# A change to a kernel

A Trainium2 kernel in raw Bass. Each change is traced through the code before it is run; then its result is given, and at the end why.

## The inputs

From the reference program:

~~~python
D_MODEL = 1024
BATCH = 1
SEQ = 256
DEPTH = 2
GRID_W = 64
CTX_LEN = 256
MLA_HEADS = 8
QK_NOPE = 64
QK_ROPE = 32
V_DIM = 64
Q_LORA = 256
KV_LORA = 128
Q_BLOCK = 128
ROPE_BASE = 10000.0
ATTN_SCALE = (QK_NOPE + QK_ROPE) ** -0.5
ATTN_W = MLA_HEADS * V_DIM
POOL_WINDOWS = (2, 4, 8, 16)
POOL_GROUPS = 4
POOL_W = D_MODEL // 2
POOL_GC = POOL_W // POOL_GROUPS
IN_W = Q_LORA + KV_LORA + QK_ROPE + POOL_W
IN_SPLITS = (Q_LORA, Q_LORA + KV_LORA, Q_LORA + KV_LORA + QK_ROPE)
MIX_W = ATTN_W + POOL_W
FNET_GROUPS = 4
FNET_GC = D_MODEL // FNET_GROUPS
D_FF_DENSE = 2816
N_EXPERTS = 8
TOP_K = 2
D_FF_EXPERT = 3584
N_EVEN = (DEPTH + 1) // 2
N_ODD = DEPTH // 2
EPS = 1e-6
kernel_name = "hybrid_mla_pool_fnet_moe_prefix_dit"
_drawn_inputs = setup_inputs
def setup_inputs(seed: int = 0) -> dict:
    key = jax.random.key(seed)
    ks = iter(jax.random.split(key, 32))
    D = D_MODEL
    HQ = MLA_HEADS * (QK_NOPE + QK_ROPE)
    HKV = MLA_HEADS * (QK_NOPE + V_DIM)
    def nrm(shape, scale):
        return jax.random.normal(next(ks), shape, jnp.float32) * scale
    return {
        "x": nrm((BATCH, SEQ, D), 1.0),
        "c": nrm((BATCH, D), 1.0),
        "ctx": nrm((BATCH, CTX_LEN, D), 1.0),
        "c_ctx": nrm((D,), 1.0),
        "ada_w": nrm((DEPTH, D, 6 * D), 0.5 * D ** -0.5),
        "ada_b": nrm((DEPTH, 6 * D), 0.02),
        "norm_mix_g": 1.0 + nrm((DEPTH, D), 0.02),
        "norm_ffn_g": 1.0 + nrm((DEPTH, D), 0.02),
        "mix_in_w": nrm((N_EVEN, D, IN_W), D ** -0.5),
        "cq_norm_g": 1.0 + nrm((N_EVEN, Q_LORA), 0.02),
        "ckv_norm_g": 1.0 + nrm((N_EVEN, KV_LORA), 0.02),
        "w_uq": nrm((N_EVEN, Q_LORA, HQ), Q_LORA ** -0.5),
        "w_ukv": nrm((N_EVEN, KV_LORA, HKV), KV_LORA ** -0.5),
        "pool_w": nrm((N_EVEN, POOL_GROUPS, POOL_GC, POOL_GC), POOL_GC ** -0.5),
        "pool_scale": 1.0 + nrm((N_EVEN, POOL_W), 0.02),
        "mix_out_w": nrm((N_EVEN, MIX_W, D), MIX_W ** -0.5),
        "ffn_w1": nrm((N_EVEN, D, D_FF_DENSE), D ** -0.5),
        "ffn_w3": nrm((N_EVEN, D, D_FF_DENSE), D ** -0.5),
        "ffn_w2": nrm((N_EVEN, D_FF_DENSE, D), D_FF_DENSE ** -0.5),
        "fnet_out_w": nrm((N_ODD, D, D), D ** -0.5),
        "router_w": nrm((N_ODD, D, N_EXPERTS), D ** -0.5),
        "moe_w1": nrm((N_ODD, N_EXPERTS, D, D_FF_EXPERT), D ** -0.5),
        "moe_w3": nrm((N_ODD, N_EXPERTS, D, D_FF_EXPERT), D ** -0.5),
        "moe_w2": nrm((N_ODD, N_EXPERTS, D_FF_EXPERT, D), D_FF_EXPERT ** -0.5),
        "final_g": 1.0 + nrm((D,), 0.02),
    }
def setup_inputs(seed=0):
    import zlib
    import numpy as np
    out = dict(_drawn_inputs(seed))
    spreads = {}
    factors = {'ctx': 4.238,
     'norm_mix_g': 6.921,
     'norm_ffn_g': 4.216,
     'cq_norm_g': 8.0,
     'ckv_norm_g': 8.0,
     'pool_scale': 6.458,
     'final_g': 2.851}
    for name, (base, spread) in spreads.items():
        noise = np.random.default_rng([zlib.crc32(name.encode()), seed]).standard_normal(out[name].shape)
        drawn = base * np.exp(spread * noise) if base else spread * noise
        out[name] = __import__('jax').numpy.asarray(drawn.astype(out[name].dtype))
    for name, factor in factors.items():
        out[name] = (out[name] * factor).astype(out[name].dtype)
    return out
~~~

## The kernel

This version passes the check below. Parts that the changes do not touch are left out, as marked.

~~~python
import math
from contextlib import ExitStack
import numpy as np
import concourse.bass as bass
from concourse import mybir
F32 = mybir.dt.float32
F32R = mybir.dt.float32r
I32 = mybir.dt.int32
ALU = mybir.AluOpType
ACT = mybir.ActivationFunctionType
AX_X = mybir.AxisListType.X
P = 128
D = 1024
KD = D // P
T = 256
# ... lines 16 to 18 left out
HEADS, NOPE, ROPE, VD = 8, 64, 32, 64
QK = NOPE + ROPE
Q_LORA, KV_LORA = 256, 128
WINDOWS = (2, 4, 8, 16)
NG = 4
GC = D // NG
F_DENSE, F_EXPERT, EXPERTS = 2816, 3584, 8
PAIR = 2 * P
GROUPS = F_DENSE // PAIR
# ... lines 28 to 31 left out
CAP = 96
MAX_ROUNDS = -(-T // CAP)
TABLE = EXPERTS * (MAX_ROUNDS + 1)
UNIT = KD * 512
UNIT_SLOTS = 3
PIECE = 2048
PIECE_SLOTS = 14
RING = PIECE_SLOTS * PIECE
SCRATCH = UNIT_SLOTS * UNIT
ADA_UNITS = 6 * D // 512
# ... lines 42 to 47 stand in the diff
_at = 0
for _name, _n in (("mix_g", 16), ("ffn_g", 16), ("final_g", 8), ("cq_g", 2), ("ckv_g", 1), ("pool_scale", 4),
                  ("ada_b", 96), ("cond", 16)):
# ... lines 51 to 55 left out
for _name, _n in (("ident", P), ("mean", P), ("before", P), ("rot", QK), ("iota8", 2 * EXPERTS),
                  ("iota", CAP), ("edge", NG * 2 * PAD), ("eps", 1)):
# ... lines 58 to 60 left out
def dense_pieces():
    order = []
    for g in range(GROUPS):
        order += [("w1", g), ("w3", g)] + ([("w2", g - 1)] if g else [])
    return order + [("w2", GROUPS - 1)]
# ... lines 66 to 70 left out
DENSE = dense_pieces()
EXPERT = expert_pieces()
PIECES = len(EXPERT)
DENSE_UNITS = -(-len(DENSE) // 2)
ADA_DENSE = {0: (0, 1), 2: (2,), 4: (3,)}
def constants():
# ... lines 77 to 112 left out
    dft = np.concatenate([chan, row], axis=1).astype(np.float32)
    return con, rope, dft
def build(nc, vec_d, con_d, rope_d, x_d, ctx_d, ada_d, mixa_d, mixb_d, attn_d, mixout_d, ffn_d,
          dft_d, fnet_d, router_d, moe_d, out_d):
    ctx = ExitStack()
    with ctx:
        def sb(name, cols, dt=F32):
            return ctx.enter_context(nc.sbuf_tensor(name, [P, cols], dt))
        def sem(name):
            return ctx.enter_context(nc.semaphore(name))
        ring = sb("ring", RING)
        split = sb("split", 6 * PIECE + 2 * KD * CAP + 2 * 4 * CAP, F32R)
# ... lines 125 to 134 left out
        bank = [ctx.enter_context(nc.psum_tensor(f"bank{b}", [P, 512], F32)) for b in range(8)]
        def view(t, at, *dims):
            n = int(np.prod(dims))
            v = t[:, at:at + n]
            if len(dims) == 2:
                return v.rearrange("p (a b) -> p a b", a=dims[0])
            if len(dims) == 3:
                return v.rearrange("p (a b c) -> p a b c", a=dims[0], b=dims[1])
            return v
# ... lines 144 to 149 left out
        scratch = SCRATCH
        square = view(ring, scratch, KD, TA)
        keys = view(ring, scratch, HEADS, TA)
        h_all = view(ring, scratch + 4096, KD, TA)
        values = view(ring, scratch + 4096, 4, HEADS * VD)
        probs = view(ring, scratch + 6144, 4, TA)
        ctxT = view(ring, scratch + 8192, KD, TC)
        queries = view(ring, scratch + 8192, HEADS, T)
        lora_sq = view(ring, scratch + 10240, 2, 512)
        rope_tmp = view(ring, scratch + 10240, 512)
        probsT = view(ring, scratch + 10240, 2, 4, T)
        mixed = view(ring, scratch + 12288, KD, T)
        pool0 = view(ring, scratch + 12288, NG, PADDED)
        cqT = view(ring, scratch + 14336, 2, T)
        ckvT = view(ring, scratch + 14848, TA)
        krT = view(ring, scratch + 15360, TA)
        ada_rows = view(ring, scratch + 15872, 512)
        square_l = view(ring, scratch, KD, T)
# ... lines 168 to 175 stand in the diff
        pool_w = view(work, 2560, NG, P)
        pool1 = view(work, 3072, NG, PADDED)
        pool2 = view(work, 3072 + NG * PADDED, NG, PADDED)
# ... lines 179 to 189 left out
        gate_at = view(work, 4800, 2, TABLE)
        assert TABLE == 32 and 3072 + 2 * NG * PADDED == 5248
        high_d = view(split, 0, SPLITS_DENSE, PIECE)
# ... lines 193 to 200 stand in the diff
            return ap.bitcast(F32)
        vec_in, con_in, x_in, ctx_in = sem("vec_in"), sem("con_in"), sem("x_in"), sem("ctx_in")
        attn_in, rope_in, router_in = sem("attn_in"), sem("rope_in"), sem("router_in")
        unit_in = [sem(f"unit_in{i}") for i in range(UNIT_SLOTS)]
        unit_free = [sem(f"unit_free{i}") for i in range(UNIT_SLOTS)]
        piece_in = [sem(f"piece_in{i}") for i in range(PIECE_SLOTS)]
        scratch_free = sem("scratch_free")
        cond_ready = sem("cond_ready")
        rows_ready, rows_taken, ada_ready, ada_taken = (
            sem("rows_ready"), sem("rows_taken"), sem("ada_ready"), sem("ada_taken"))
        rows_zero = sem("rows_zero")
        h_high, h_low = sem("h_high"), sem("h_low")
        squared, mean_ready, root_ready = sem("squared"), sem("mean_ready"), sem("root_ready")
# ... lines 214 to 225 left out
        pv_ready, pv_taken = sem("pv_ready"), sem("pv_taken")
        pool_ready, pool_taken = sem("pool_ready"), sem("pool_taken")
        proj_ready, residual = sem("proj_ready"), sem("residual")
# ... lines 229 to 236 stand in the diff
            sem("gap_ready"), sem("odds_ready"), sem("mask_ready"), sem("rank_ready"), sem("loops_ready"))
        pick_ready, gathered, x_high, x_low = sem("pick_ready"), sem("gathered"), sem("x_high"), sem("x_low")
        e_high, e_low, e_used = sem("e_high"), sem("e_low"), sem("e_used")
# ... lines 240 to 248 left out
        units, first_unit = [], {}
        def add(name, src, cols):
            first_unit.setdefault(name, len(units))
            units.append((src, cols))
        def add_ada(part):
            for u in range(4):
                add(f"ada{part}_{u}", ada_d[part // PARTS, 4 * (part % PARTS) + u], UNIT)
        for part in range(1):
            add_ada(part)
        add("mixa", mixa_d, KD * 512)
        add("mixb", mixb_d, KD * 416)
        for part in (1, 2, 3):
            add_ada(part)
        for n in range(2):
            add("mixout", mixout_d[n], KD * 512)
        for n in range(DENSE_UNITS):
            m = min(2, len(DENSE) - 2 * n)
            if n in ADA_DENSE:
                for u in ADA_DENSE[n]:
                    add(f"ada4_{u}", ada_d[1, 4 + u], UNIT)
            add(f"ffn{n}", ffn_d[n][:, 0:m * PIECE], m * PIECE)
        for u in range(2):
            add(f"ada5_{u}", ada_d[1, 8 + u], UNIT)
        add("dft", dft_d, 4 * 512)
        for n in range(2):
            add("fnet", fnet_d[n], KD * 512)
        for u in range(2, 4):
            add(f"ada5_{u}", ada_d[1, 8 + u], UNIT)
        unit_uses = [len(range(s, len(units), UNIT_SLOTS)) for s in range(UNIT_SLOTS)]
        def unit_slot(n):
            return n % UNIT_SLOTS
        def unit_wait(eng, n):
            eng.wait_ge(unit_in[unit_slot(n)], 16 * (n // UNIT_SLOTS + 1))
        def rows_of(run):
            return rstd[:, T:TA] if run == 6 else ada_rows[:, 0:P * len(RUNS[run][1])]
        def piece_view(n):
# ... lines 285 to 293 stand in the diff
        RUNS = [(part, (0, 1, 2, 3), 6, 7) for part in range(4)] + [(4, (0, 1, 2, 3), 2, 3), (5, (0, 1), 0, 1), (5, (2, 3), 7, 7)]
        RUN_OF = {(part, u): n for n, (part, us, _, _) in enumerate(RUNS) for u in us}
        PREP = [("kr", 0)] + [("q", p) for p in range(4)] + [(kind, p) for p in range(4) for kind in ("rot", "k")] \
            + [("v", p) for p in range(4)]
        PREP_BY = ["act" if kind in ("q", "k", "v") else "dve" for kind, _ in PREP]
# ... lines 299 to 309 left out
        def _(sp):
            def unit_load(n):
                src, cols = units[n]
                s = unit_slot(n)
# ... lines 314 to 319 stand in the diff
            sp.dma_start(ctxT, ctx_d).then_inc(ctx_in, 16)
            for n in range(first_unit["mixb"] + 1):
                unit_load(n)
# ... lines 323 to 358 stand in the diff
            rounds = sp.value_load(loops[0:1, 1:2], min_val=1, max_val=MAX_ROUNDS)
            with sp.If(rounds > 1):
                with sp.Fori(1, rounds) as r:
                    with sp.Fori(0, EXPERTS) as e:
                        expert_loads(e, EXPERTS * r + e)
            sp.wait_ge(out_ready, KD)
            sp.dma_start(out_d, view(ring, 0, KD * T)).then_inc(stored, 16)
            sp.wait_ge(stored, 16)
        @block.gpsimd
        def _(pool):
# ... lines 369 to 386 left out
            for g, w in enumerate(WINDOWS):
                at = (pool1 if g % 2 == 0 else pool2)[:, g, PAD - w // 2:PAD - w // 2 + T]
# ... lines 389 to 392 left out
                nc.gpsimd.tensor_tensor(at, at, pool0[:, g, PAD:PAD + T], ALU.subtract).then_inc(pooled, 1)
        @block.scalar
        def _(act):
# ... lines 396 to 403 left out
            def root(stage, source):
                act.wait_ge(mean_ready, stage + 1)
                nc.scalar.activation(rstd[:, 0:source.shape[-1]], source, ACT.Sqrt, bias=C("eps")).then_inc(root_ready, 1)
# ... lines 407 to 412 left out
            def adac(layer, part, k, who=0):
                at = 96 * layer + 2 * (KD * part + k) + who
# ... lines 415 to 422 left out
            for n in range(2):
                act.wait_ge(mixa_ready, n + 1)
                nc.scalar.activation(pool0[:, 2 * n:2 * n + 2, PAD:PAD + T],
                                     bank[1 + n][:, :].rearrange("p (a b) -> p a b", a=2), ACT.Copy).then_inc(mixa_taken, 1)
# ... lines 427 to 434 left out
            for n, (kind, p) in enumerate(PREP):
# ... lines 436 to 439 left out
                if kind == "q":
                    nc.scalar.activation(queries[0:QK, 2 * p:2 * p + 2, :],
                                         b[0:QK, :].rearrange("p (a b) -> p a b", a=2), ACT.Copy).then_inc(prep_act, 1)
                elif kind == "k":
                    nc.scalar.activation(keys[0:NOPE, 2 * p, :], b[0:NOPE, :], ACT.Copy)
                    nc.scalar.activation(keys[0:NOPE, 2 * p + 1, :], b[NOPE:P, :], ACT.Copy).then_inc(prep_act, 1)
                else:
                    nc.scalar.activation(values[:, p, :], b[:, :], ACT.Copy).then_inc(prep_act, 1)
                if (kind, p) == ("q", 3):
                    act.wait_ge(kr_roped, 1)
                    for hd in range(HEADS):
                        nc.scalar.activation(keys[NOPE:QK, hd, :], krT[NOPE:QK, :], ACT.Copy).then_inc(kr_spread, 1)
            act.wait_ge(pooled, NG)
            def turn_probs(n):
# ... lines 454 to 457 left out
                nc.scalar.activation(probsT[:, hd % 2, :, q * P:(q + 1) * P],
                                     bank[3 + n % 2][:, :].rearrange("p (a b) -> p a b", a=4), ACT.Copy).then_inc(probsT_taken, 1)
# ... lines 460 to 468 left out
                turn_probs(n)
            for g in range(NG):
# ... lines 471 to 476 stand in the diff
                    nc.scalar.activation(square_l[:, k, :], x[:, k, :], ACT.Square).then_inc(squared, 1)
            squares(0)
# ... lines 479 to 483 left out
            for q in range(len(DENSE)):
                if q % 2 == 0:
                    unit_wait(act, first_unit[f"ffn{q // 2}"])
                if q >= SPLITS_DENSE:
                    act.wait_ge(used, q - SPLITS_DENSE + 1)
                nc.scalar.activation(high_d[:, q % SPLITS_DENSE, :], piece_view(q), ACT.Copy).then_inc(high_ready, 1)
# ... lines 490 to 496 left out
                if done >= 0 and DENSE[done][0] == "w3":
# ... lines 498 to 501 left out
                    nc.scalar.activation(hidden_parts[g % 2][:, 0], hidden_tmp, ACT.Copy).then_inc(hidden_high, 1)
            squares(KD)
# ... lines 504 to 521 stand in the diff
            shifts(32, h, [(0, lambda k: adac(1, 3, k))])
            act.wait_ge(logits_ready, 1)
            nc.scalar.activation(logits_e, bank[4][0:EXPERTS, 0:T], ACT.Copy).then_inc(logits_taken, 1)
# ... lines 525 to 530 stand in the diff
                act.wait_ge(gathered, i + 1)
                for n in range(2):
                    ins = nc.scalar.activation(x_parts[:, 0, 4 * n:4 * n + 4, :],
                                               bank[5 + n][:, 0:4 * CAP].rearrange("p (a b) -> p a b", a=4), ACT.Copy)
                ins.then_inc(x_high, 1)
            def take_y(done):
                act.wait_ge(e_used, PIECES * done)
                nc.scalar.activation(y_tok[:, 0:512], bank[2][0:CAP, :], ACT.Copy).then_inc(y_act, 1)
            def hidden_top(i, b):
                act.wait_ge(e_turned, BLOCKS * i + (b + 1))
                if b > 0:
                    act.wait_ge(e_used, PIECES * i + (EXPERT.index(("w2", b - 1, 1)) + 1))
                nc.scalar.activation(hidden_e_parts[:, 0], bank[4][:, 0:4 * CAP].rearrange("p (a b) -> p a b", a=4),
                                     ACT.Copy).then_inc(e_hidden_high, 1)
            def expert(i):
                first = isinstance(i, int)
                for q in range(PIECES):
                    if not (first and q < SPLITS):
                        act.wait_ge(e_used, PIECES * i + (q - SPLITS + 1))
                        make_high(i, q)
                    if q == 2 and not first:
                        take_y(i)
                    done = EXPERT[q - SPLITS] if q >= SPLITS else None
# ... lines 554 to 562 left out
                    if q == 28:
                        act.wait_ge(spread_turned, i + 1)
                        nc.scalar.activation(spread, bank[7][0:CAP, 0:T], ACT.Copy).then_inc(spread_taken, 1)
# ... lines 566 to 577 left out
        def _(dve):
# ... lines 579 to 583 left out
            def modulation(slot, name, lo, layer, part, who=0):
                at = 96 * layer + 2 * KD * part + who
                scale = ada[:, at:at + 2 * KD - who].rearrange("p (a b) -> p a b", b=2)[:, :, 0] if who == 0 else \
                    ada[:, at - 1:at - 1 + 2 * KD].rearrange("p (a b) -> p a b", b=2)[:, :, 1]
                link(nc.vector.scalar_tensor_tensor(out=moda[:, slot * KD:(slot + 1) * KD], in0=scale, scalar=1.0,
                                                    in1=V(name)[:, lo:lo + KD], op0=ALU.add, op1=ALU.mult))
# ... lines 590 to 595 left out
            def take_ada(run):
                dve.wait_ge(ada_ready, run + 1)
                part, us, _, b = RUNS[run]
                at, n = 96 * (part // PARTS) + 32 * (part % PARTS) + 8 * us[0], 8 * len(us)
                turned = bank[b][:, 0:16 * n].rearrange("p (a b) -> p a b", b=32)
                for who in range(2):
                    out = ada[:, at:at + n].rearrange("p (a b) -> p a b", b=2)[:, :, who]
                    ins = nc.vector.tensor_tensor(out, turned[:, :, who], V("ada_b")[:, at // 2:(at + n) // 2], ALU.add)
# ... lines 604 to 607 left out
                link(nc.vector.reciprocal(rstd[:, 0:n], rstd[:, 0:n]))
            def scale(source, target, slot, lo=0):
                for k in range(KD):
# ... lines 611 to 616 stand in the diff
                        dve.wait_ge(proj_ready, 4 * n + k // 2 + 1)
                    at = 96 * layer + 2 * (KD * part + k)
                    nc.vector.scalar_tensor_tensor(out=x[:, k, :], in0=bank[banks[k // 2]][:, (k % 2) * T:(k % 2) * T + T],
                                                   scalar=ada[:, at:at + 1], in1=x[:, k, :],
                                                   op0=ALU.mult, op1=ALU.add).then_inc(residual, 1)
            dve.wait_ge(vec_in, 16)
            reciprocal(0, TA)
            for k in range(KD):
                for n, source in enumerate((x, ctxT)):
                    nc.vector.tensor_tensor(h_all[:, k, n * T:(n + 1) * T], source[:, k, :],
# ... lines 627 to 677 left out
            def attended(hd):
                dve.wait_ge(pv_ready, hd + 1)
                if hd == 0:
                    dve.wait_ge(pooled, NG)
                lo = (hd % 2) * VD
                nc.vector.tensor_copy(mixed[lo:lo + VD, hd // 2, :], bank[5][lo:lo + VD, 0:T]).then_inc(pv_taken, 1)
# ... lines 684 to 711 left out
            for k in range(KD):
                dve.wait_ge(h_high, k + 1)
                at = 2 * (KD * 3 + k)
                nc.vector.scalar_tensor_tensor(out=h_parts[:, 1, k, :], in0=h[:, k, :], scalar=ada[:, at:at + 1],
                                               in1=plain(h_parts[:, 0, k, :]), op0=ALU.add, op1=ALU.subtract).then_inc(h_low, 1)
            for q in range(len(DENSE)):
                coming = q - SPLITS_DENSE
                if coming >= 0 and DENSE[coming][0] == "w3":
# ... lines 720 to 722 left out
                    if g >= 1:
                        dve.wait_ge(hidden_high, g)
                        dve.wait_ge(hidden_low, g)
# ... lines 726 to 729 left out
                nc.vector.tensor_tensor(low_d[:, q % SPLITS_DENSE, :], piece_view(q), plain(high_d[:, q % SPLITS_DENSE, :]),
                                        ALU.subtract).then_inc(low_ready, 1)
                if q % 2 or q == len(DENSE) - 1:
                    u = first_unit[f"ffn{q // 2}"]
                    dve.wait_ge(low_ready, q + 1)
                    dve.sem_inc(unit_free[unit_slot(u)], 1)
                if coming >= 0 and DENSE[coming][0] == "w3":
                    dve.wait_ge(hidden_high, g + 1)
                    nc.vector.tensor_tensor(hidden_parts[g % 2][:, 1], hidden_tmp, plain(hidden_parts[g % 2][:, 0]),
                                            ALU.subtract).then_inc(hidden_low, 1)
# ... lines 740 to 744 left out
            add_projected(None, FFN_BANKS, 0, 5)
            reciprocal(2, T)
            scale(x, h, 3)
# ... lines 748 to 766 stand in the diff
            take_rows(6)
            dve.wait_ge(logits_turned, 1)
            def cols(at, n):
                return small[:, at:at + n]
            def eights(at):
                return cols(at, 16).rearrange("p (a b) -> p a b", a=2)
            def one(at):
                return cols(at, 2).rearrange("p (a b) -> p a b", a=2)
# ... lines 775 to 779 left out
            for hot, top in ((hot1, top1), (hot2, top2)):
# ... lines 781 to 787 left out
                if hot is hot1:
# ... lines 789 to 792 left out
            nc.vector.tensor_tensor(cols(64, 2), top2[:, :, 0], top1[:, :, 0], ALU.subtract).then_inc(gap_ready, 1)
# ... lines 794 to 838 left out
            def take_y(done):
                dve.wait_ge(e_used, PIECES * done)
                nc.vector.tensor_copy(y_tok[:, 512:1024], bank[3][0:CAP, :]).then_inc(y_dve, 1)
            def add_part(pair, last_turn=False):
                for k in (2 * pair, 2 * pair + 1):
                    at = 96 + 2 * (KD * 5 + k)
                    ins = nc.vector.scalar_tensor_tensor(out=x[:, k, :], in0=bank[5 + pair % 3][:, (k % 2) * T:(k % 2) * T + T],
                                                   scalar=ada[:, at:at + 1], in1=x[:, k, :],
# ... lines 847 to 851 left out
            def hidden_rest(i, b):
                dve.wait_ge(e_hidden_high, BLOCKS * i + (b + 1))
                nc.vector.tensor_tensor(hidden_e_parts[:, 1], bank[4][:, 0:4 * CAP].rearrange("p (a b) -> p a b", a=4),
                                        plain(hidden_e_parts[:, 0]), ALU.subtract).then_inc(e_hidden_low, 1)
            def expert(i):
                first = isinstance(i, int)
                for q in range(PIECES):
                    done = EXPERT[q - SPLITS] if q >= SPLITS else None
                    if done and done[0] == "w3" and done[2] == 1:
                        b = done[1]
                        dve.wait_ge(e_gate, BLOCKS * i + (b + 1))
                        dve.wait_ge(e_used, PIECES * i + (q - SPLITS + 1))
# ... lines 864 to 870 stand in the diff
                    if q == hidden_at(0):
                        hidden_rest(i, 0)
                    if done and done[0] == "w2" and done[2] == 1 and done[1] + 1 < BLOCKS:
                        hidden_rest(i, done[1] + 1)
                    if not first and q in (9, 11, 13, 15):
# ... lines 876 to 901 left out
        def _(pe):
            mm = nc.tensor.matmul
# ... lines 904 to 906 left out
            def ada_unit(part, u):
                n, run = first_unit[f"ada{part}_{u}"], RUN_OF[part, u]
                unit_wait(pe, n)
# ... lines 910 to 917 left out
                pe.wait_ge(ada_done, 4 * part + u + 1)
                pe.sem_inc(unit_free[unit_slot(n)], 1)
                if u == RUNS[run][1][-1]:
                    pe.sem_inc(rows_ready, 1)
            def ada_turn(run):
# ... lines 923 to 925 left out
                rows = rows_of(run)
                for n in range(len(RUNS[run][1])):
                    last = nc.tensor.transpose(bank[RUNS[run][3]][:, n * P:(n + 1) * P], rows[:, n * P:(n + 1) * P], C("ident"))
                last.then_inc(ada_ready, 1)
            def mean(stage, before, source, out):
                for k in range(KD):
                    if stage:
                        pe.wait_ge(squared, before + k + 1)
                    last = mm(out, C("mean"), source[:, k, :], start=(k == 0), stop=(k == KD - 1))
                last.then_inc(mean_ready, 1)
            def project(name, source, banks, ready_sem):
                for n in range(2):
                    u = first_unit[name] + n
                    unit_wait(pe, u)
                    w = unit(u, 512)
                    for j in range(4):
                        c = 4 * n + j
                        for k in range(KD):
                            last = mm(bank[banks[c // 2]][:, (c % 2) * T:(c % 2) * T + T], w[:, k, j * P:(j + 1) * P],
                                      source[:, k, :], start=(k == 0), stop=(k == KD - 1))
                        if c % 2:
                            last.then_inc(ready_sem, 1)
# ... lines 948 to 953 stand in the diff
            ada_unit(0, 0)
            pe.wait_ge(squared, 2)
# ... lines 956 to 959 left out
            u = first_unit["mixa"]
            unit_wait(pe, u)
            w = unit(u, 512)
            for c in range(4):
                for k in range(KD):
                    if c == 0:
                        pe.wait_ge(h_latent, k + 1)
                    last = mm(bank[1 + c // 2][:, (c % 2) * T:(c % 2) * T + T], w[:, k, c * P:(c + 1) * P],
# ... lines 968 to 971 left out
            pe.sem_inc(unit_free[unit_slot(u)], 1)
            u = first_unit["mixb"]
            unit_wait(pe, u)
# ... lines 975 to 988 left out
            pe.sem_inc(unit_free[unit_slot(u)], 1)
# ... lines 990 to 994 left out
            mm(bank[1][:, :], C("mean"), lora_sq[:, 1, :], start=True, stop=True).then_inc(lora_mean, 1)
# ... lines 996 to 1038 left out
            def attend(hd):
# ... lines 1040 to 1042 left out
                lo = (hd % 2) * VD
# ... lines 1044 to 1067 left out
            pe.wait_ge(pooled, NG)
# ... lines 1069 to 1074 left out
            pe.wait_ge(pool_taken, NG)
# ... lines 1076 to 1080 left out
            for q, (kind, g) in enumerate(DENSE):
                high, low = (view(split, n * PIECE + (q % SPLITS_DENSE) * PIECE, PIECE) for n in (0, SPLITS_DENSE))
                pe.wait_ge(high_ready, q + 1)
                if kind == "w2":
                    pe.wait_ge(hidden_low, g + 1)
# ... lines 1086 to 1089 left out
                for n, (w, right) in enumerate(((high, 0), (high, 1), (low, 0))):
                    if n == 2:
                        pe.wait_ge(low_ready, q + 1)
                    if kind == "w2":
                        w = w.rearrange("p (a b) -> p a b", a=2)
                        for j in range(2):
                            for k in range(KD):
                                last = mm(bank[FFN_BANKS[k // 2]][:, (k % 2) * T:(k % 2) * T + T], w[:, j, k * P:(k + 1) * P],
                                          hidden_parts[g % 2][:, right, j, :],
                                          start=(g == 0 and n == 0 and j == 0 and k % 2 == 0),
                                          stop=(g == GROUPS - 1 and n == 2 and j == 1), skip_group_check=True)
                    else:
                        w = w.rearrange("p (a b) -> p a b", a=KD)
                        for j in range(2):
                            for k in range(KD):
                                if q == 0 and n < 2 and j == 0:
                                    pe.wait_ge(h_low if n else h_high, k + 1)
                                last = mm(bank[kind == "w3"][:, j * T:(j + 1) * T],
                                          w[:, k, j * P:(j + 1) * P], h_parts[:, right, k, :],
                                          start=(n == 0 and j == 0 and k == 0), stop=(n == 2 and k == KD - 1),
                                          skip_group_check=True)
                last.then_inc(used, 1)
                for u in ADA_DENSE.get((q + 1) // 2, ()) if q % 2 and q > 1 else ():
# ... lines 1113 to 1115 left out
            pe.wait_ge(hidden_ready, GROUPS)
            mean(2, 2 + KD, square_l, bank[2][:, 0:T])
            for u in range(2):
                ada_unit(5, u)
            ada_turn(5)
# ... lines 1121 to 1154 stand in the diff
            pe.wait_ge(router_in, 16)
            for k in range(KD):
                pe.wait_ge(h_ready, KD + k + 1)
                last = mm(bank[4][0:EXPERTS, 0:T], router[:, k, :], h[:, k, :], start=(k == 0), stop=(k == KD - 1))
# ... lines 1159 to 1170 left out
            pe.sem_inc(scratch_free, 1)
            pe.wait_ge(mask_ready, 1)
            mask, all0, all1 = small[:, 184:200], small[:, 224:232], small[:, 232:240]
            mm(bank[5][:, 0:16], C("before"), mask, start=True, stop=False)
            mm(bank[5][:, 8:16], C("mean"), all0, start=False, stop=True).then_inc(rank_ready, 1)
            mm(bank[4][:, 0:8], C("mean"), all0, start=True, stop=False)
            mm(bank[4][:, 0:8], C("mean"), all1, start=False, stop=True).then_inc(counts_ready, 1)
            def gather(i):
                pe.wait_ge(pick_ready, i + 1)
                for k in range(KD):
                    for t in range(2):
                        last = mm(bank[5 + k // 4][:, (k % 4) * CAP:(k % 4 + 1) * CAP], h_tok[:, t, k * P:(k + 1) * P],
                                  pick[:, t, :], start=(t == 0), stop=(t == 1))
                last.then_inc(gathered, 1)
            def combine(done, pair):
# ... lines 1186 to 1189 left out
                for k in (2 * pair, 2 * pair + 1):
                    last = mm(bank[5 + pair % 3][:, (k % 2) * T:(k % 2) * T + T],
                              y_tok[:, k * P:(k + 1) * P], spread, start=True, stop=True)
                last.then_inc(part_ready[pair], 1)
            def expert(i):
# ... lines 1195 to 1202 stand in the diff
                            pe.wait_ge(e_hidden_low, BLOCKS * i + (b + 1))
                            if b == 0 and not first:
                                pe.wait_ge(y_act, i)
                                pe.wait_ge(y_dve, i)
                    elif half == 0 and not (first and b == 0):
                        pe.wait_ge(e_gate if kind == "w1" else e_hidden, BLOCKS * i + b)
                    for n, (w, right) in enumerate(((high, 0), (high, 1), (low, 0))):
                        if n == 1 and q == 0:
                            pe.wait_ge(x_low, i + 1)
                        if n == 2:
                            pe.wait_ge(e_low, PIECES * i + (q + 1))
                        if kind == "w2":
                            w = w.rearrange("p (a b) -> p a b", a=2)
                            for j in range(2):
                                for m in range(2):
                                    last = mm(bank[2 + m][0:CAP, :], hidden_e_parts[:, right, 2 * half + j, :],
                                              w[:, j, m * 512:(m + 1) * 512], start=(b == 0 and half == 0 and n == 0 and j == 0),
                                              stop=(b == BLOCKS - 1 and half == 1 and n == 2 and j == 1))
                        else:
                            w = w.rearrange("p (a b) -> p a b", a=4)
                            for k in range(4):
                                last = mm(bank[kind == "w3"][0:CAP, :], x_parts[:, right, 4 * half + k, :], w[:, k, :],
# ... lines 1225 to 1260 left out
def kernel(**inputs):
# ... lines 1262 to 1266 left out
    def rows(w, cols):
        return w.reshape(KD, P, -1, cols).transpose(2, 1, 0, 3).reshape(-1, P, KD * cols)
    def dense(w1, w3, w2):
        of = {"w1": rows(w1, PAIR), "w3": rows(w3, PAIR),
              "w2": w2.reshape(GROUPS, 2, P, D).transpose(0, 2, 1, 3).reshape(GROUPS, P, PIECE)}
        pieces = [of[w][g] for w, g in DENSE] + [np.zeros((P, PIECE), np.float32)] * (len(DENSE) % 2)
# ... lines 1273 to 1278 left out
    con, rope, dft = constants()
# ... lines 1280 to 1285 left out
    low = Q_LORA + KV_LORA + ROPE
# ... lines 1287 to 1313 left out
~~~

## The check

Each version is built for the chip and then run in the instruction-level simulator with its race detector on. The run must end, and the outputs must be finite and agree with the reference within bounds. A version can fail by a data race, a semaphore race, a deadlock, NaN or inf, wrong values, a read of memory that it has not written, or a refusal by the build. The simulator fills memory that was never written with NaN and refuses most reads of bytes that still belong to an earlier tile. The race detector takes semaphore waits and drains, with what follows from them, as order. Queue order serves between TensorE's matmuls and transposes, except in the row-tile case below; on another engine it does not order a compute instruction's write after an earlier compute instruction's read, whatever the distance. It also counts as data races, when nothing orders them, two engines on one PSUM bank and 32-partition quadrant, reads included; two matmuls from different row tiles of one tiling mode into one bank and quadrant; and two Pool instructions in which different Q7 cores both read or both write the same 16 partitions, the cores being counted from each operand's start partition. A wait on an engine's compute instruction covers its earlier compute instructions. Most reads of SBUF or PSUM bytes last written under another tensor's name are refused, padding included.

## Change 1, to the kernel above

~~~diff
--- before.py
+++ after.py
@@ -42,6 +42,8 @@
 PARTS = 3
 SPLITS = 3
 SPLITS_DENSE = 2
+MIXER_BUFFERS = 3
+PRODUCTS = ((0, 0), (0, 1), (1, 0))
 PAD = 8
 PADDED = T + 2 * PAD
 VEC = {}
@@ -168,8 +170,6 @@
         h = view(ring, scratch + 4096, KD, T)
         gate_tmp = view(ring, scratch + 6144, 2, 2, T)
         hidden_tmp = view(ring, scratch + 7168, 2, T)
-        spectrum = view(ring, scratch + 8192, 2, NG, 2 * GC)
-        fourier = view(ring, scratch + 12288, KD, T)
         assert scratch + 16384 == RING
         w_uq = view(work, 0, 2, HEADS * QK)
         w_ukv = view(work, 1536, 2, HEADS * VD)
@@ -193,8 +193,11 @@
         low_d = view(split, SPLITS_DENSE * PIECE, SPLITS_DENSE, PIECE)
         h_parts = view(split, 4 * PIECE, 2, KD, T)
         hidden_parts = [view(split, 6 * PIECE + n * 2 * 2 * T, 2, 2, T) for n in range(2)]
-        high_e = view(split, 0, SPLITS, PIECE)
-        low_e = view(split, SPLITS * PIECE, SPLITS, PIECE)
+        spectrum = [view(split, n * 4096, 2, NG, 2 * GC) for n in range(2)]
+        rows_parts = [view(split, 8192 + n * 4 * T, 2, 2, T) for n in range(2)]
+        fourier = [view(split, 10240 + n * KD * T, KD, T) for n in range(2)]
+        high_e = [view(split, 2 * n * PIECE, PIECE) for n in range(SPLITS)]
+        low_e = [view(split, (2 * n + 1) * PIECE, PIECE) for n in range(SPLITS)]
         x_parts = view(split, 6 * PIECE, 2, KD, CAP)
         hidden_e_parts = view(split, 6 * PIECE + 2 * KD * CAP, 2, 4, CAP)
         def plain(ap):
@@ -229,8 +232,10 @@
         high_ready, low_ready, used = sem("high_ready"), sem("low_ready"), sem("used")
         gate_ready, hidden_ready, hidden_high, hidden_low = (
             sem("gate_ready"), sem("hidden_ready"), sem("hidden_high"), sem("hidden_low"))
-        spec_ready, spec_act, spec_dve = sem("spec_ready"), sem("spec_act"), sem("spec_dve")
-        four_ready, four_act, four_dve = sem("four_ready"), sem("four_act"), sem("four_dve")
+        mixer_high, mixer_low, mixer_used = sem("mixer_high"), sem("mixer_low"), sem("mixer_used")
+        spec_ready, spec_high, spec_low = sem("spec_ready"), sem("spec_high"), sem("spec_low")
+        rows_high, rows_low = sem("rows_high"), sem("rows_low")
+        four_ready, four_high, four_low = sem("four_ready"), sem("four_high"), sem("four_low")
         logits_ready, logits_taken, logits_turned = sem("logits_ready"), sem("logits_taken"), sem("logits_turned")
         tok_ready, tok_taken, counts_ready = sem("tok_ready"), sem("tok_taken"), sem("counts_ready")
         gap_ready, odds_ready, mask_ready, rank_ready, loops_ready = (
@@ -285,9 +290,25 @@
             u = first_unit[f"ffn{n // 2}"]
             return view(ring, unit_slot(u) * UNIT + (n % 2) * PIECE, PIECE)
         last_slots = [unit_slot(len(units) - n) for n in (3, 2, 1)]
-        SLOT_ORDER = [7, 9, 13, 10, 11, 2 * last_slots[0], 2 * last_slots[0] + 1, 12, 6] \
-            + [2 * u + n for u in last_slots[1:] for n in range(2)] + [8]
+        SLOT_ORDER = [7, 10, 11, 12, 9, 13] + [2 * u + n for u in last_slots for n in range(2)] + [6, 8]
         assert sorted(SLOT_ORDER) == list(range(PIECE_SLOTS))
+        PIECES_AFTER = {first_unit[f"ffn{n}"]: (q,) for q, n in enumerate((8, 10, 12, 14))}
+        PIECES_AFTER[first_unit["fnet"] + 1] = (4, 5)
+        MIXER = {"fnet": [(first_unit["fnet"] + n, k, 512) for n in range(2) for k in range(0, KD, 2)]}
+        MIXER_AT = {"fnet": 4096}
+        mixer_pieces, first_piece = [], {}
+        for name, pieces in MIXER.items():
+            first_piece[name] = len(mixer_pieces)
+            mixer_pieces += [(u, k, cols, MIXER_AT[name] + 2048 * (n % MIXER_BUFFERS))
+                             for n, (u, k, cols) in enumerate(pieces)]
+        def mixer_source(m):
+            u, k, cols, _ = mixer_pieces[m]
+            return view(ring, unit_slot(u) * UNIT + k * cols, 2 * cols)
+        def mixer_part(m, n):
+            _, _, cols, at = mixer_pieces[m]
+            return view(split, at + 1024 * n, 2 * cols)
+        dft_at = unit_slot(first_unit["dft"]) * UNIT
+        dft_rows = view(ring, dft_at + 4 * GC, 2, 2, T)
         def landed(q):
             return view(ring, SLOT_ORDER[q % PIECE_SLOTS] * PIECE, PIECE)
         MIX_BANKS, FFN_BANKS, FNET_BANKS = (0, 1, 4, 5), (4, 5, 6, 7), (2, 3, 4, 5)
@@ -314,6 +335,20 @@
                 if n >= UNIT_SLOTS:
                     sp.wait_ge(unit_free[s], n // UNIT_SLOTS)
                 sp.dma_start(ring[:, s * UNIT:s * UNIT + cols], src).then_inc(unit_in[s], 16)
+            def slot_free(q):
+                slot = SLOT_ORDER[q]
+                if slot in (7, 10, 11, 12):
+                    sp.wait_ge(mean_ready, 2)
+                elif slot == 9:
+                    sp.wait_ge(hidden_low, GROUPS)
+                elif slot == 13:
+                    sp.wait_ge(ada_ready, 2 * PARTS)
+                elif slot < 2 * UNIT_SLOTS:
+                    sp.wait_ge(unit_free[slot // 2], unit_uses[slot // 2])
+                elif slot == 6:
+                    sp.wait_ge(mean_ready, 4)
+                else:
+                    sp.wait_ge(scratch_free, 1)
             sp.dma_start(vec[:, :], vec_d).then_inc(vec_in, 16)
             sp.dma_start(xT[:, :], x_d).then_inc(x_in, 16)
             sp.dma_start(con[:, :], con_d).then_inc(con_in, 16)
@@ -323,36 +358,21 @@
             sp.dma_start(work[:, 0:3072], attn_d).then_inc(attn_in, 16)
             sp.dma_start(work[NOPE:QK, 5248:5760], rope_d).then_inc(rope_in, 16)
             sp.dma_start(view(work, 5760, KD * EXPERTS), router_d).then_inc(router_in, 16)
-            for n in range(first_unit["mixb"] + 1, len(units) - 2):
+            for n in range(first_unit["mixb"] + 1, len(units)):
                 unit_load(n)
-            def slot_free(q):
-                slot = SLOT_ORDER[q]
-                if slot in (7, 9):
-                    sp.wait_ge(hidden_low, GROUPS)
-                elif slot == 13:
-                    sp.wait_ge(ada_ready, 2 * PARTS)
-                elif slot in (10, 11):
-                    sp.wait_ge(four_ready, 4)
-                elif slot < 2 * UNIT_SLOTS:
-                    sp.wait_ge(unit_free[slot // 2], unit_uses[slot // 2])
-                elif slot == 12:
-                    sp.wait_ge(proj_ready, 8)
-                elif slot == 6:
-                    sp.wait_ge(mean_ready, 4)
-                else:
-                    sp.wait_ge(scratch_free, 1)
-            def expert_loads(e, i):
-                for q in range(PIECES):
+                for q in PIECES_AFTER.get(n, ()):
+                    slot_free(q)
+                    sp.dma_start(landed(q), moe_d[0, q]).then_inc(piece_in[q], 16)
+            def expert_loads(e, i, start=0):
+                for q in range(start, PIECES):
                     if not isinstance(i, int):
                         sp.wait_ge(e_low, PIECES * i + (q - PIECE_SLOTS + 1))
                     elif q >= PIECE_SLOTS:
                         sp.wait_ge(e_low, q - PIECE_SLOTS + 1)
                     else:
                         slot_free(q)
-                        if q in (3, 5):
-                            unit_load(len(units) - (2 if q == 3 else 1))
                     sp.dma_start(landed(q), moe_d[e, q]).then_inc(piece_in[q % PIECE_SLOTS], 16)
-            expert_loads(0, 0)
+            expert_loads(0, 0, start=6)
             with sp.Fori(1, EXPERTS) as e:
                 expert_loads(e, e)
             sp.wait_ge(loops_ready, 1)
@@ -471,6 +491,12 @@
                 act.wait_ge(pool_ready, g // 2 + 1)
                 nc.scalar.activation(mixed[:, NG + g, :], bank[3 + g // 2][:, (g % 2) * T:(g % 2) * T + T], ACT.Copy,
                                      scale=V("pool_scale")[:, g:g + 1]).then_inc(pool_taken, 1)
+            def mixer_highs(name, lo=0, hi=None):
+                for m in range(first_piece[name] + lo, first_piece[name] + (len(MIXER[name]) if hi is None else hi)):
+                    if m - first_piece[name] >= MIXER_BUFFERS:
+                        act.wait_ge(mixer_used, m - MIXER_BUFFERS + 1)
+                    unit_wait(act, mixer_pieces[m][0])
+                    nc.scalar.activation(mixer_part(m, 0), mixer_source(m), ACT.Copy).then_inc(mixer_high, 1)
             def squares(need):
                 for k in range(KD):
                     act.wait_ge(residual, need + k + 1)
@@ -504,18 +530,20 @@
             root(2, bank[2][:, 0:T])
             act.wait_ge(ada_taken, 4)
             shifts(24, h, [(0, lambda k: adac(1, 0, k))])
-            for f in range(0, 8, 2):
+            unit_wait(act, first_unit["dft"])
+            nc.scalar.activation(rows_parts[0], dft_rows, ACT.Copy).then_inc(rows_high, 1)
+            for f in range(8):
                 act.wait_ge(spec_ready, f + 1)
-                nc.scalar.activation(spectrum[:, f // NG, f % NG, :], bank[2 + f % 4][:, :], ACT.Copy).then_inc(spec_act, 1)
-            for f in (0, 2):
+                nc.scalar.activation(spectrum[0][:, f // NG, f % NG, :], bank[2 + f % 4][:, :], ACT.Copy).then_inc(spec_high, 1)
+            for f in range(4):
                 act.wait_ge(four_ready, f + 1)
-                nc.scalar.activation(fourier[:, 2 * f:2 * f + 2, :],
-                                     bank[(6, 7, 0, 1)[f]][:, :].rearrange("p (a b) -> p a b", a=2), ACT.Copy).then_inc(four_act, 1)
+                nc.scalar.activation(fourier[0][:, 2 * f:2 * f + 2, :],
+                                     bank[(6, 7, 0, 1)[f]][:, :].rearrange("p (a b) -> p a b", a=2), ACT.Copy).then_inc(four_high, 1)
+            mixer_highs("fnet")
             def make_high(i, q):
                 act.wait_ge(piece_in[q % PIECE_SLOTS], 16 * (PIECES // PIECE_SLOTS) * i + 16 * (q // PIECE_SLOTS + 1))
-                nc.scalar.activation(high_e[:, q % SPLITS, :], landed(q), ACT.Copy).then_inc(e_high, 1)
-            for q in range(SPLITS):
-                make_high(0, q)
+                nc.scalar.activation(high_e[q % SPLITS], landed(q), ACT.Copy).then_inc(e_high, 1)
+            make_high(0, 0)
             squares(2 * KD)
             root(3, bank[6][:, 0:T])
             act.wait_ge(ada_taken, 6)
@@ -525,6 +553,8 @@
             for f in range(4):
                 act.wait_ge(tok_ready, f + 1)
                 nc.scalar.activation(h_tok[:, f // 2, (f % 2) * 512:(f % 2) * 512 + 512], bank[f][:, :], ACT.Copy).then_inc(tok_taken, 1)
+            for q in range(1, SPLITS):
+                make_high(0, q)
             act.wait_ge(gap_ready, 1)
             nc.scalar.activation(small[:, 66:68], small[:, 64:66], ACT.Exp).then_inc(odds_ready, 1)
             def take_gathered(i):
@@ -611,6 +641,15 @@
                     nc.vector.scalar_tensor_tensor(out=target[:, k, lo:lo + T], in0=source[:, k, :],
                                                    scalar=moda[:, slot * KD + k:slot * KD + k + 1],
                                                    in1=rstd[:, lo:lo + T], op0=ALU.mult, op1=ALU.mult).then_inc(scaled, 1)
+            def mixer_lows(name, lo=0, hi=None):
+                for m in range(first_piece[name] + lo, first_piece[name] + (len(MIXER[name]) if hi is None else hi)):
+                    dve.wait_ge(mixer_high, m + 1)
+                    nc.vector.tensor_tensor(mixer_part(m, 1), mixer_source(m), plain(mixer_part(m, 0)),
+                                            ALU.subtract).then_inc(mixer_low, 1)
+                    u = mixer_pieces[m][0]
+                    if m + 1 == len(mixer_pieces) or mixer_pieces[m + 1][0] != u:
+                        dve.wait_ge(mixer_low, m + 1)
+                        dve.sem_inc(unit_free[unit_slot(u)], 1)
             def add_projected(n, banks, layer, part):
                 for k in range(KD):
                     if k % 2 == 0 and n is not None:
@@ -748,19 +787,23 @@
             take_rows(5)
             take_ada(5)
             modulation(4, "ffn_g", KD, 1, 4)
-            for f in range(1, 8, 2):
-                dve.wait_ge(spec_ready, f + 1)
-                nc.vector.tensor_copy(spectrum[:, f // NG, f % NG, :], bank[2 + f % 4][:, :]).then_inc(spec_dve, 1)
-            for f in (1, 3):
-                dve.wait_ge(four_ready, f + 1)
-                nc.vector.tensor_copy(fourier[:, 2 * f:2 * f + 2, :],
-                                      bank[(6, 7, 0, 1)[f]][:, :].rearrange("p (a b) -> p a b", a=2)).then_inc(four_dve, 1)
+            def rest(source, parts):
+                return nc.vector.tensor_tensor(parts[1], source, plain(parts[0]), ALU.subtract)
+            dve.wait_ge(rows_high, 1)
+            rest(dft_rows, rows_parts).then_inc(rows_low, 1)
+            for f in range(8):
+                dve.wait_ge(spec_high, f + 1)
+                rest(bank[2 + f % 4][:, :], [p[:, f // NG, f % NG, :] for p in spectrum]).then_inc(spec_low, 1)
+            for f in range(4):
+                dve.wait_ge(four_high, f + 1)
+                rest(bank[(6, 7, 0, 1)[f]][:, :].rearrange("p (a b) -> p a b", a=2),
+                     [p[:, 2 * f:2 * f + 2, :] for p in fourier]).then_inc(four_low, 1)
+            mixer_lows("fnet")
             def make_low(i, q):
                 dve.wait_ge(e_high, PIECES * i + (q + 1))
-                nc.vector.tensor_tensor(low_e[:, q % SPLITS, :], landed(q), plain(high_e[:, q % SPLITS, :]),
+                nc.vector.tensor_tensor(low_e[q % SPLITS], landed(q), plain(high_e[q % SPLITS]),
                                         ALU.subtract).then_inc(e_low, 1)
-            for q in range(SPLITS):
-                make_low(0, q)
+            make_low(0, 0)
             add_projected(1, FNET_BANKS, 1, 2)
             reciprocal(3, T)
             scale(x, h, 4)
@@ -864,7 +907,7 @@
                         if not (first and b == 0):
                             dve.wait_ge(e_turned, BLOCKS * i + b)
                         nc.vector.tensor_tensor(hidden_e, gate_e, bank[1][0:CAP, :], ALU.mult).then_inc(e_hidden, 1)
-                    if not (first and q < SPLITS):
+                    if not (first and q == 0):
                         make_low(i, q)
                     if q == 2 and not first:
                         take_y(i)
@@ -948,6 +991,25 @@
                     ready_count[0] += 2
                     pe.wait_ge(ready_sem, ready_count[0])
                     pe.sem_inc(unit_free[unit_slot(u)], 1)
+            def project_parts(name, source, banks, ready_sem):
+                for m in range(first_piece[name], first_piece[name] + len(MIXER[name])):
+                    u, k0, cols, _ = mixer_pieces[m]
+                    n = u - first_unit[name]
+                    parts = [mixer_part(m, part).rearrange("p (a b) -> p a b", a=2) for part in range(2)]
+                    pe.wait_ge(mixer_high, m + 1)
+                    for left, right in PRODUCTS:
+                        if left == 1:
+                            pe.wait_ge(mixer_low, m + 1)
+                        for j in range(4):
+                            c = 4 * n + j
+                            for k in range(2):
+                                last = mm(bank[banks[c // 2]][:, (c % 2) * T:(c % 2) * T + T], parts[left][:, k, j * P:(j + 1) * P],
+                                          source[right][:, k0 + k, :],
+                                          start=((left, right) == PRODUCTS[0] and k0 + k == 0 and c % 2 == 0),
+                                          stop=((left, right) == PRODUCTS[-1] and k0 + k == KD - 1), skip_group_check=True)
+                            if (left, right) == PRODUCTS[-1] and k0 == KD - 2 and c % 2:
+                                last.then_inc(ready_sem, 1)
+                    pe.sem_inc(mixer_used, 1)
             ready_count = [0]
             pe.wait_ge(con_in, 16)
             pe.wait_ge(cond_ready, 1)
@@ -1121,34 +1183,33 @@
             u = first_unit["dft"]
             unit_wait(pe, u)
             chan = view(ring, unit_slot(u) * UNIT, 2, 2 * GC)
-            rows = view(ring, unit_slot(u) * UNIT + 4 * GC, 2, 2, T)
             pe.wait_ge(h_ready, KD)
             for f in range(8):
                 t, g = f // NG, f % NG
                 if f >= 4:
-                    pe.wait_ge(spec_dve if f % 2 else spec_act, f // 2 - 1)
+                    pe.wait_ge(spec_low, f - 3)
                 for k in range(2):
                     last = mm(bank[2 + f % 4][:, :], h[:, 2 * g + k, t * P:(t + 1) * P], chan[:, k, :],
                               start=(k == 0), stop=(k == 1))
                 last.then_inc(spec_ready, 1)
-            pe.wait_ge(spec_act, 4)
-            pe.wait_ge(spec_dve, 4)
+            pe.wait_ge(spec_low, 8)
+            pe.wait_ge(rows_low, 1)
+            pe.sem_inc(unit_free[unit_slot(u)], 1)
             pe.wait_ge(ada_taken, 6)
             for c in range(KD):
                 n = 0
-                for t in range(2):
-                    for part in range(2):
+                for part in range(2):
+                    for t in range(2):
                         at = part * GC + (c % 2) * P
-                        last = mm(bank[(6, 7, 0, 1)[c // 2]][:, (c % 2) * T:(c % 2) * T + T],
-                                  spectrum[:, t, c // 2, at:at + P], rows[:, part, t, :], start=(n == 0), stop=(n == 3))
-                        n += 1
+                        for left, right in PRODUCTS:
+                            last = mm(bank[(6, 7, 0, 1)[c // 2]][:, (c % 2) * T:(c % 2) * T + T],
+                                      spectrum[left][:, t, c // 2, at:at + P], rows_parts[right][:, part, t, :],
+                                      start=(n == 0), stop=(n == 11))
+                            n += 1
                 if c % 2:
                     last.then_inc(four_ready, 1)
-            pe.wait_ge(four_ready, 4)
-            pe.sem_inc(unit_free[unit_slot(u)], 1)
-            pe.wait_ge(four_act, 2)
-            pe.wait_ge(four_dve, 2)
-            project("fnet", fourier, FNET_BANKS, proj_ready)
+            pe.wait_ge(four_low, 4)
+            project_parts("fnet", fourier, FNET_BANKS, proj_ready)
             mean(3, 2 + 2 * KD, square_l, bank[6][:, 0:T])
             for u in range(2, 4):
                 ada_unit(5, u)
@@ -1195,8 +1256,7 @@
                 first = isinstance(i, int)
                 pe.wait_ge(x_high, i + 1)
                 for q, (kind, b, half) in enumerate(EXPERT):
-                    high = view(split, (q % SPLITS) * PIECE, PIECE)
-                    low = view(split, (SPLITS + q % SPLITS) * PIECE, PIECE)
+                    high, low = high_e[q % SPLITS], low_e[q % SPLITS]
                     pe.wait_ge(e_high, PIECES * i + (q + 1))
                     if kind == "w2":
                         if half == 0:
~~~

### Trace

1. The hunks, in order.
   - Constants: `MIXER_BUFFERS = 3` and `PRODUCTS`.
   - `spectrum` and `fourier` leave the ring's scratch for `split`. `rows_parts` is new. `high_e`/`low_e` become interleaved lists.
   - Semaphores: `spec_*`, `four_*`, `rows_*` and `mixer_*`.
   - `SLOT_ORDER`, `PIECES_AFTER`, mixer tables, `dft_rows`.
   - sp: `slot_free` moves up, and expert pieces 0 to 5 load among the units.
   - act: `mixer_highs`, spectrum and fourier highs; `make_high(0, 0)` early, pieces 1 and 2 later.
   - dve: lows for all of these; `make_low(0, 0)` early, the rest inside `expert`.
   - pe: `project_parts`, three products in the DFT row pass; `high, low` taken from the lists.

2. Space in `split`: it has 6*2048 = 12288 columns, then 2*8*96 + 2*4*96 = 2304, total 14592.
   - `spectrum[n]`: 2*4*512 = 4096 each, 0 to 8191.
   - `rows_parts[n]`: 1024 each, 8192 to 10239.
   - `fourier[n]`: 2048 each, 10240 to 14335.
   - Mixer buffers: 4096 + 2048*(0..2), so 4096 to 10239, high at +0 and low at +1024, each 2*512.
   - All fit; no tensor grows.

3. Overlaps in `split` by time. Dense parts use 0 to 8191, `h_parts` 8192 to 12287, `hidden_parts` 12288 to 14335. Can act's `rows_parts[0]` write (8192) meet a matmul still reading `h_parts`? Act first runs `root(2, ...)`, which waits `mean_ready` 3. PE issues that mean after the dense loop, and a wait on it covers earlier PE instructions. Spectrum and fourier writes come later still. DVE's lows follow the corresponding highs. DVE's earlier reads of `split`, such as `plain(h_parts[:, 0])`, precede `used`, and act's writes come after `squares(KD)` waits on DVE's residual. Closed.

4. Mixer buffer 0 highs write 4096 to 5119, over `spectrum[1]`, which PE reads in the row pass and DVE wrote. Act reaches `mixer_highs` after `four_ready` 4, whose last increment follows every row-pass matmul. The low at 5120 is DVE's after `mixer_high`. Buffer 2 covers 8192 to 10239, `rows_parts`, also read last before `four_ready` 4. Buffers end at 10239, so fourier survives. Closed.

5. Mixer reuse: eight pieces, (unit 0, k=0,2,4,6), then unit 1. Piece m >= 3 waits `mixer_used` m-2. PE issues `pe.sem_inc(mixer_used, 1)` as a standalone instruction right after the matmuls, with no wait on them. The skill's PSUM page says that a sequencer increment after a matmul can fire while it is in flight. The old code is careful: `project` does `pe.wait_ge(ready_sem, ready_count[0])` before `pe.sem_inc(unit_free...)`, and `ada_unit` waits `ada_done` first. Here, for m=0, `last` carries only a `ready_sem` increment when `k0 == KD - 2`; at k0=0 nothing waits. So does `mixer_used` = 1 order piece 0's matmuls before act's write of piece 3 into 4096?

6. Test whether anything else orders it. For m=3 act waits `mixer_used` 1 and `unit_wait`, then writes 4096 to 5119. PE's later waits before the increment: `mixer_high` 1 and `mixer_low` 1, neither a completion of PE's own matmuls. `proj_ready` rises only at m=3 and m=7, and act does not wait on it there. DVE's write of low 3 at 5120 waits only `mixer_high` 4. So on piece 0's high part and on piece 0's low part, only the standalone increment stands between PE's read and the overwrite. The unknown is whether `pe.sem_inc` drains; the skill grants completion only to engine-attached updates or a drain. Printed usage elsewhere, where every unit release has a wait on completed matmuls, agrees with it not draining. One old case needs a look: `pe.sem_inc(scratch_free, 1)` and `mixa`'s have omitted lines before them, so they do not decide.

7. Ring: the fnet units' lifetimes. `unit_free` for them now comes from DVE after `dve.wait_ge(mixer_low, m + 1)`, which also covers act's read since low follows high. The dft unit is released after `spec_low` 8 and `rows_low` 1: the chan matmuls precede `spec_ready`, hence `spec_low`; act's and DVE's row reads precede `rows_low`. One increment per unit, as before. Closed.

8. Early pieces: q=0 slot 7, q=1..3 slots 10, 11, 12, each after ffn8, 10, 12, 14; `DENSE_UNITS` is 33 pieces in 17 units, so those names exist. Slots 7, 10, 11 and 12 are ring columns 14336 to 16383 and 20480 to 26623; scratch starts at 12288.
   - Slot 7 is scratch+2048 to 4095: the upper half of `square`/`keys`, and beyond `square_l`'s k=0..7 (KD*T = 2048). The guard is `mean_ready` 2, the FFN mean after attention. `h` sits at scratch+4096, `hidden_tmp` at +7168 in slot 9.
   - Slots 10 to 12 are scratch+8192 to 14335, holding `queries`, `probsT`, `mixed` and `pool0`. The mixing projection reads `mixed`, and its residual precedes the squares that feed mean 2. Slot 13 is 14336 to 16383, with `ada_rows`, guarded by `ada_ready` 6.

9. Does the load order stall? Piece 4 (slot 9) waits `hidden_low` 11, piece 5 `ada_ready` 6, both placed after fnet's second unit. The later `ada5_2` and `ada5_3` units load behind them. `hidden_low` 11 comes from the dense phase and `ada_ready` 6 from `ada_turn(5)`, run before the DFT; neither needs `ada5_2`. The remaining loads start at q=6: SLOT_ORDER entries 6 to 11 are unit slots, waiting total uses; entry 12 is slot 6, 13 is slot 8. The final ada units are released by `ada_unit`. No cycle.

10. Expert highs: `high_e[0]` at 0 and `low_e[0]` at 2048 lie over `spectrum[0]`, finished by `four_ready` 4, so `make_high(0, 0)` during the projection touches 0 to 2047, clear of 4096 upward. Pieces 1 and 2 (4096 to 12287) come after act's `tok_ready` waits, whose matmuls follow the projection. DVE's low 1 and 2 follow those highs. `e_high` still counts in order 0, 1, 2.

11. PSUM: DVE reads a bank only after act's high of it has finished, and PE rewrites bank 2+f%4 after `spec_low` f-3, so f=4 waits 1. `project_parts` starts each bank only on even c, k0=0, and odd c relies on the cleared bits, as the Trainium skill's zero-region account allows. Banks 2 to 5 were last read under `spec_low` 8. Matmuls take F32R parts written as F32R on both sides; DVE subtracts through `plain`.

12. Forecast: slots, values and progress hold up. The exposed place is the release of mixer buffers by a standalone increment with no wait on the final matmul's completion before it, unlike the releases in `project` and `ada_unit`. Pieces 3 to 7 overwrite buffers whose reads nothing orders, on every schedule, so a data race is the expected first failure.

Verdict before the run: it fails with a data race (chance of passing: 10 in 100).

### Result

The version failed with a data race.

~~~text
RaceCondition: Single-core race (core 0)
WRITE(split) without proper synchronization with prior op READ(split) which is PE instruction #2731, but this WRITE is only synchronized with PE instructions through #2722.
Prior Instruction I-6155 :  PE Matmult out=[dt.float32@bank2_set:[[512, 128], [1, 256]]] in=[dt.float32r@split_set+12288:[[14592, 128], [1, 256]], dt.float32r@split_set+4096:[[14592, 128], [1, 128]]] start_tensor_calc=False stop_tensor_calc=False tile_size=(128, 128) tile_position=(0, 0) 
Current Instruction I-1399 : ACT Activation wait:S[unit_in2]>=240 out=[dt.float32r@split_set+4096:[[14592, 128], [1, 1024]]] in=[dt.float32@ring_set+11264:[[28672, 128], [1, 1024]], 0, 1, 0] func=ActivationFunctionType.Copy  update:S[mixer_high]++1
~~~

## Trying a fix

Steps 5 and 6 found this fault. PE #2731 is piece 0's first (0, 1) product, reading `split` 4096 and `fourier[1]` at 12288. ACT I-1399 writes piece 3's high part there, from ring 11264. The standalone `mixer_used` increment covers PE only through #2722.

~~~diff
--- before.py
+++ after.py
@@ -1010,5 +1010,10 @@
                             if (left, right) == PRODUCTS[-1] and k0 == KD - 2 and c % 2:
                                 last.then_inc(ready_sem, 1)
-                    pe.sem_inc(mixer_used, 1)
+                    if k0 == KD - 2:
+                        ready_count[0] += 2
+                        pe.wait_ge(ready_sem, ready_count[0])
+                        pe.sem_inc(mixer_used, 1)
+                    else:
+                        last.then_inc(mixer_used, 1)
             ready_count = [0]
             pe.wait_ge(con_in, 16)
~~~

Pieces 0 to 2 and 4 to 6 now raise `mixer_used` from their final matmul. Pieces 3 and 7 end in one that already raises `proj_ready`, so PE waits for 6 and 8 before the standalone increment, the pattern of `project`. Mixout leaves `ready_count` at 4, so those totals match `add_projected`. Each piece still adds one. Act needs nothing from PE beyond earlier pieces, so no cycle appears. The main risk is a second fault behind the first. Chance of passing: 86 in 100.

The patched version passed the check.

The passing run confirms that attached `mixer_used` increments, plus the waits at pieces 3 and 7, order the buffer reads; the patched version was not run on a chip. It cures the fault. It gives up PE's free run from piece 3 into piece 4. Piece 7's wait orders more than needed, since Act waits for `mixer_used` 5 at most. That mixout leaves `ready_count` at 4 rests on a left-out call.

## Why change 1 failed

A standalone PE increment does not cover the matmuls before it; one attached to the last matmul, or one after a wait on its completion or an explicit drain, does. The message shows the rule for the check, and the Trainium skill's PSUM page gives it for silicon, so a chip could read overwritten weights (not run). Before the change the matmuls read the fnet weights from the ring, and `project` released each unit only after `pe.wait_ge(ready_sem, ready_count[0])`.

The trace in hindsight. The forecast was right. Steps 5 and 6 decided it: one found the increment that is not on the matmul, the other checked that piece 0's waits in PE show no completion of its matmuls. The message settles step 6's open doubt about `pe.sem_inc`. Step 6's remark on every unit release rested partly on left-out lines at `mixa`, as it said itself, and at `mixb`, which it did not name. The claims about the DVE low write and about pieces 4 to 7 follow from the same lines, but the failing run stopped at the first pair, and the patched version mends them together, so no run tested them alone.

To carry over. When a change adds a buffer ring read by TensorE, check that each release count is attached to the last matmul reading the buffer or to a later one, or follows a drain or a wait on such a matmul's completion; a standalone PE increment with none of these does not order the reads before it.
